# A change to a kernel

A Trainium2 kernel in raw Bass. Each change is traced through the code before it is run; then its result is given, and at the end why.

## The inputs

From the reference program:

~~~python
D_MODEL = 1024
BATCH = 1
SEQ = 512
DEPTH = 2
GRID_W = 64
CTX_LEN = 256
EPS = 1e-6
ADA_SCALE = 0.5
HEAD_DIM = 128
BLOCK = 128
A_Q_HEADS = 8
A_KV_HEADS = 2
A_REP = A_Q_HEADS // A_KV_HEADS
WINDOW = 128
B_Q_HEADS = 8
B_KV_HEADS = 2
B_REP = B_Q_HEADS // B_KV_HEADS
ROPE_THETA = 10000.0
A_Q = A_Q_HEADS * HEAD_DIM
A_KV = A_KV_HEADS * HEAD_DIM
B_Q = B_Q_HEADS * HEAD_DIM
B_KV = B_KV_HEADS * HEAD_DIM
ATTN_SPLITS = [A_Q, A_KV, A_KV, A_Q, B_Q, B_KV, B_KV, B_Q]
ATTN_IN = sum(ATTN_SPLITS)
ATTN_WIDTH = A_Q + B_Q
D_INNER = 2 * D_MODEL
SSM_HEAD_DIM = 64
SSM_HEADS = D_INNER // SSM_HEAD_DIM
SSM_GROUPS = 8
D_STATE = 128
D_CONV = 3
SSM_CHUNK = 128
CONV_DIM = D_INNER + 2 * SSM_GROUPS * D_STATE
SSM_SPLITS = [D_INNER, CONV_DIM, 2 * SSM_HEADS]
SSM_IN = sum(SSM_SPLITS)
kernel_name = "hybrid_ctx_prefix_attn_ssd_backbone"
_drawn_inputs = setup_inputs
def setup_inputs(seed: int = 0) -> dict:
    key = jax.random.key(seed)
    ks = jax.random.split(key, 24)
    na = (DEPTH + 1) // 2
    ns = DEPTH // 2
    nrm = lambda k, shape, scale: jax.random.normal(k, shape, jnp.float32) * scale
    dt0 = jnp.exp(jax.random.uniform(ks[16], (ns, 2, SSM_HEADS), jnp.float32, math.log(1e-3), math.log(1e-1)))
    return {
        "x": nrm(ks[0], (BATCH, SEQ, D_MODEL), 1.0),
        "c": nrm(ks[1], (BATCH, D_MODEL), 1.0),
        "ctx": nrm(ks[2], (BATCH, CTX_LEN, D_MODEL), 1.0),
        "c_ctx": nrm(ks[3], (D_MODEL,), 1.0),
        "w_ada": nrm(ks[4], (DEPTH, D_MODEL, 3 * D_MODEL), ADA_SCALE * D_MODEL ** -0.5),
        "b_ada": nrm(ks[5], (DEPTH, 3 * D_MODEL), 0.01),
        "norm_pre": 1.0 + nrm(ks[6], (DEPTH, D_MODEL), 0.05),
        "norm_post": 1.0 + nrm(ks[7], (DEPTH, D_MODEL), 0.05),
        "attn_w_in": nrm(ks[8], (na, D_MODEL, ATTN_IN), D_MODEL ** -0.5),
        "attn_w_out": nrm(ks[9], (na, ATTN_WIDTH, D_MODEL), ATTN_WIDTH ** -0.5),
        "attn_sink": nrm(ks[10], (na, A_Q_HEADS), 0.5),
        "attn_q_norm": 1.0 + nrm(ks[11], (na, HEAD_DIM), 0.05),
        "attn_k_norm": 1.0 + nrm(ks[12], (na, HEAD_DIM), 0.05),
        "ssm_w_in": nrm(ks[13], (ns, D_MODEL, SSM_IN), D_MODEL ** -0.5),
        "ssm_conv_w": nrm(ks[14], (ns, D_CONV, CONV_DIM), D_CONV ** -0.5),
        "ssm_conv_b": nrm(ks[15], (ns, CONV_DIM), 0.01),
        "ssm_dt_bias": dt0 + jnp.log(-jnp.expm1(-dt0)),
        "ssm_a_log": jnp.log(jax.random.uniform(ks[17], (ns, 2, SSM_HEADS), jnp.float32, 1.0, 16.0)),
        "ssm_d": 1.0 + nrm(ks[18], (ns, SSM_HEADS), 0.1),
        "ssm_norm": 1.0 + nrm(ks[19], (ns, D_INNER), 0.05),
        "ssm_w_out": nrm(ks[20], (ns, D_INNER, D_MODEL), D_INNER ** -0.5),
    }
def setup_inputs(seed=0):
    import zlib
    import numpy as np
    out = dict(_drawn_inputs(seed))
    spreads = {}
    factors = {'b_ada': 2.812,
     'norm_post': 2.793,
     'attn_sink': 8.0,
     'attn_q_norm': 8.0,
     'attn_k_norm': 8.0,
     'ssm_conv_b': 8.0,
     'ssm_d': 4.044,
     'ssm_norm': 4.054}
    for name, (base, spread) in spreads.items():
        noise = np.random.default_rng([zlib.crc32(name.encode()), seed]).standard_normal(out[name].shape)
        drawn = base * np.exp(spread * noise) if base else spread * noise
        out[name] = __import__('jax').numpy.asarray(drawn.astype(out[name].dtype))
    for name, factor in factors.items():
        out[name] = (out[name] * factor).astype(out[name].dtype)
    return out
~~~

## The kernel

This version passes the check below. Parts that the changes do not touch are left out, as marked.

~~~python
import concourse.bass as bass
from concourse import mybir
from contextlib import ExitStack
P = 128
D_MODEL, SEQ, CTX = 1024, 512, 256
TOK = CTX + SEQ
TT = TOK // P
CT = CTX // P
KT = D_MODEL // P
EPS = 1e-6
HEADS = 16
GROUPS = 4
SCALE = P ** -0.5
NR = 4
ADA = 3 * KT
ADA_EARLY = 2 * KT
MASKED = -float(2 ** 100)
SSM_GROUPS = 8
SSM_HEADS = 32
# ... lines 20 to 22 left out
LT = SEQ // P
# ... lines 24 to 37 left out
NROWS = 168
def build(nc, io):
    f32, f32r = mybir.dt.float32, mybir.dt.float32r
    ALU, ACT, AX = mybir.AluOpType, mybir.ActivationFunctionType, mybir.AxisListType
    PE_, V_, A_, G_ = nc.tensor, nc.vector, nc.scalar, nc.gpsimd
    ds = bass.ds
    keep = ExitStack()
    def sbuf(stack, name, shape, dt=f32):
        return stack.enter_context(nc.sbuf_tensor(name, shape, dt))
    def psum(name, shape):
        return keep.enter_context(nc.psum_tensor(name, shape, f32))
    def sem(name):
        return keep.enter_context(nc.semaphore(name))
    def f(ap):
        return ap.bitcast(f32)
    wraw = sbuf(keep, "wraw", [P, NR, KT, P])
    whi = sbuf(keep, "whi", [P, 2, KT, P], f32r)
    wlo = sbuf(keep, "wlo", [P, 2, KT, P], f32r)
    cols = sbuf(keep, "cols", [P, NCOLS])
    ident = sbuf(keep, "ident", [P, P])
    identr = sbuf(keep, "identr", [P, P], f32r)
    ones = sbuf(keep, "ones", [P, P])
    mod = sbuf(keep, "mod", [P, 2 * ADA, 2])
# ... lines 61 to 64 left out
    gain = sbuf(keep, "gain", [P, 2, KT, 2])
    ssq = sbuf(keep, "ssq", [P, 4, 8])
    vvar = sbuf(keep, "vvar", [P, 4, 8])
    rstd = sbuf(keep, "rstd", [P, 4, 8])
    half = sbuf(keep, "half", [P, 8])
    nothing = sbuf(keep, "nothing", [P, 1])
    gcolx = sbuf(keep, "gcolx", [P, 2, KT, 2])
    psL = [psum("psL0", [P, 512]), psum("psL1", [P, 512])]
    psC = psum("psC", [P, 512])
    psS = psum("psS", [P, 1024])
    psT = psum("psT", [P, 1024])
    psV = psum("psV", [P, 512])
# ... lines 77 to 121 left out
    X1 = sbuf(ph, "X1", [P, TT, D_MODEL])
    with ExitStack() as s:
        Yparts = sbuf(s, "Yparts", [P, HEADS, 2, TOK], f32r)
        Yhi, Ylo = Yparts[:, :, 0, :], Yparts[:, :, 1, :]
        Yraw = X1[:, :, :].rearrange("p t d -> p (t d)")[:, 2 * D_MODEL:2 * D_MODEL + 2 * TOK].rearrange(
            "p (a b) -> p a b", a=2)
        Yo = sbuf(s, "Yo", [P, TT, D_MODEL])
# ... lines 129 to 139 stand in the diff
    at = 0
    for name, n in (("U", 3 * TOK + SEQ), ("sz", LT * GW), ("E", DIRS * GH * P), ("y1", 2 * GW), ("y2", GW),
                    ("y3", GW), ("yg", GW)):
        places[name] = x1flat[:, at:at + n]
        at += n
# ... lines 145 to 150 stand in the diff
        acu = sbuf(s, "acu", [P, TT, 2 * SSM_HEADS])
        ahi = sbuf(s, "ahi", [P, TT, 2 * SSM_HEADS], f32r)
        alo = sbuf(s, "alo", [P, TT, 2 * SSM_HEADS], f32r)
        cumT = sbuf(s, "cumT", [P, SEQ], f32r)
        eye2 = sbuf(s, "eye2", [P, 2 * SSM_HEADS])
        gsel = sbuf(s, "gsel", [P, DIRS, GH], f32r)
# ... lines 157 to 166 stand in the diff
        bthi = sbuf(s, "bthi", [P, TT, P], f32r)
        btlo = sbuf(s, "btlo", [P, TT, P], f32r)
# ... lines 169 to 183 left out
        CTH = sbuf(s, "CTH", [P, TOK])
# ... lines 185 to 202 left out
    s_raw_weights_loaded = [sem(f"raw_weights_loaded{i}") for i in range(NR)]
    s_constants_made = sem("constants_made")
    s_weight_hi, s_weight_lo, s_weight_used = sem("weight_hi"), sem("weight_lo"), sem("weight_used")
# ... lines 206 to 209 left out
    s_gain_columns = sem("gain_columns")
    s_sum_of_squares, s_variance, s_rstd = sem("sum_of_squares"), sem("variance"), sem("rstd")
    s_x_normed = sem("x_normed")
    s_x_transposed, s_h_scaled, s_h_hi, s_h_lo = sem("x_transposed"), sem("h_scaled"), sem("h_hi"), sem("h_lo")
# ... lines 214 to 226 left out
    s_out_half, s_out_evacuated, s_out_squares = sem("out_half"), sem("out_evacuated"), sem("out_squares")
    s_gate_columns, s_gate_diag, s_gate_rows_out = sem("gate_columns"), sem("gate_diag"), sem("gate_rows_out")
    s_residual, s_out_stored = sem("residual"), sem("out_stored")
# ... lines 230 to 247 left out
    W_DT = W_OUT0 + 2 * KT
    W_SSM = W_DT + 1
    W_OUT1 = W_SSM + 6 * SSM_GROUPS
    USES_SSM = [n + 2 * KT // NR for n in USES_OUT0]
# ... lines 252 to 275 left out
    def col(name, i=0, n=1):
        a = COLS[name][0] + i
        return cols[:, a:a + n]
    s_x1_stored = sem("x1_stored")
    s_dt_step, s_dt_projected, s_rows_loaded, s_triangles = sem("dt_step"), sem("dt_projected"), sem("rows_loaded"), sem("triangles")
    s_a_split, s_running_sums = sem("a_split"), sem("running_sums")
    s_dt_evacuated = sem("dt_evacuated")
    s_tile_ctx_projected, s_tile_lat_projected = sem("tile_ctx_projected"), sem("tile_lat_projected")
    s_conv_mid_ctx, s_conv_mid_lat = sem("conv_mid_ctx"), sem("conv_mid_lat")
    s_conv_ctx, s_conv_lat, s_conv_tanh, s_conv_done = sem("conv_ctx"), sem("conv_lat"), sem("conv_tanh"), sem("conv_done")
# ... lines 286 to 300 left out
    s_z_weight_used, s_conv_ctx_step, s_conv_lat_step, s_b_tokens_lo, s_halved_columns = (sem("z_weight_used"), sem("conv_ctx_step"), sem("conv_lat_step"),
# ... lines 302 to 304 left out
    dt_x, dt_nx, dt_e, dt_u, dt_l, dt_a = (
        x1flat[:, UEND + i * TT * 2 * SSM_HEADS:UEND + (i + 1) * TT * 2 * SSM_HEADS].rearrange(
# ... lines 307 to 312 stand in the diff
        return ap.unsqueeze(2).broadcast_to([P, n, 2])
    block = keep.enter_context(nc.Block())
    @block.sync
    def _(sp):
        sp.dma_start(csilu[:], io["cvec"]).then_inc(s_small_loaded, 16)
        sp.dma_start(cols[:], io["cols"]).then_inc(s_small_loaded, 16)
# ... lines 319 to 395 left out
        for c in range(NR, 2 * KT):
            if c == KT + NR:
                sp.wait_ge(s_y_lo, HEADS)
                for t in range(TT):
                    sp.dma_start(X1[:, t, :], io["xc"][t]).then_inc(s_x_reloaded, 16)
            sp.wait_ge(s_weight_lo, W_OUT0 + c - NR + 1)
            sp.dma_start(wraw[:, c % NR], io["w_out0"][c]).then_inc(s_raw_weights_loaded[c % NR], 16)
        sp.wait_ge(s_weight_lo, W_OUT0 + 2 * KT)
        sp.dma_start(wraw[:, NR - 1, :, 0:2 * SSM_HEADS], io["w_dt"]).then_inc(s_raw_weights_loaded[NR - 1], 16)
        def tile_load(q, q3):
            sp.wait_ge(s_weight_lo, W_SSM + q - 2 if not (isinstance(q, int) and q < 3) else W_OUT0 + 2 * KT - 3 + q)
# ... lines 407 to 418 stand in the diff
                tile_load(6 * g + 4 + c, (4 + c) % 3)
        def y1_store(g):
            sp.wait_ge(s_y_out, LT * (g + 1))
            sp.wait_ge(s_y1_stored, 16 * g + 16)
            sp.dma_start(io["y1_spill"][g], YT[:]).then_inc(s_y1_stored, 16)
# ... lines 424 to 461 left out
        return None
# ... lines 463 to 469 stand in the diff
        else:
            eng.wait_ge(s_weight_used, OUT_WUSED[layer] + c - c // KT + 1)
    def lat(u, i):
        return u if i == 3 else u[:, CTX:TOK]
# ... lines 474 to 481 left out
    def _(act):
# ... lines 483 to 506 left out
        def h_scaled(k):
# ... lines 508 to 512 left out
            ps = (psS, psT)[k % 2]
# ... lines 514 to 589 left out
        def attention(r, last):
            for s in range(SLOTS + 3):
# ... lines 592 to 627 left out
                if s < SLOTS:
                    lo, hi, a = window(s % BLOCKS, s // BLOCKS < 2)
                    act.wait_ge(s_inv_denominator, n + 1)
                    A_.activation(PR[:, s % 2, a:TOK], PR[:, s % 2, a:TOK], ACT.Copy,
                                  scale=rinv[:, s % 2:s % 2 + 1]).then_inc(s_probs_normed, 1)
# ... lines 633 to 643 left out
        def out_squares(layer, nh, t, yo, junk):
# ... lines 645 to 647 left out
            else:
                act.wait_ge(s_out_half, n + 1)
            if nh or t:
                act.wait_ge(s_out_squares, n)
            A_.activation(junk[:], yo[:, t, 0:512] if nh == 0 else tok_bank[t], ACT.Square,
                          accum_out=ssq[:, 1 + nh, t:t + 1]).then_inc(s_out_squares, 1)
        def x_squares(t):
# ... lines 655 to 661 stand in the diff
            for c in range(KT):
                if 2 <= nh * KT + c and not (nh == 1 and c < 2):
                    out_hi(nh * KT + c)
                if nh == 0:
# ... lines 666 to 674 left out
                if nh == 0 and c in (5, 7):
                    v = (c - 5) // 2
                    act.wait_ge(s_gate_diag_used, KT * (v + 1))
                    A_.activation(grow[:, v, :], psT[:, :], ACT.Copy).then_inc(s_gate_rows_out, 1)
            if nh == 0:
                out_hi(KT)
# ... lines 681 to 736 stand in the diff
        for i in range(STEPS):
            A_.activation(TAB[:, R_DEC + i, 0:SSM_HEADS], cT[:, FWD[i], 0:SSM_HEADS], ACT.Exp)
            last = A_.activation(TAB[:, R_DEC + i, SSM_HEADS:H2_], cT[:, BWD[i], SSM_HEADS:H2_], ACT.Exp)
# ... lines 740 to 749 stand in the diff
            if not first:
# ... lines 751 to 767 stand in the diff
            act.wait_ge(s_y_gated1, LT * g + c + 1)
            A_.activation(y1[:, 0:GW], yg, ACT.Square, accum_out=yss[:, 0:1]).then_inc(s_y_squares, 1)
        def y_norm(g, c):
            act.wait_ge(s_y_rstd, LT * g + c + 1)
            A_.activation(ynm[:], yg, ACT.Copy, scale=yrs[:, 0:1]).then_inc(s_y_normed, 1)
        def y_out(g, c):
# ... lines 774 to 777 left out
            for i in range(2):
                last = A_.activation(YT[:, i, c * P:(c + 1) * P], psV[:, i * P:(i + 1) * P], ACT.Copy,
                                     scale=gnorm[:, i:i + 1])
# ... lines 781 to 892 left out
        for nh in range(2):
# ... lines 894 to 914 left out
    def _(dve):
# ... lines 916 to 933 left out
            V_.scalar_tensor_tensor(gain[:, 0, k, :], mod[:, KT + k, :], scale1[:, k:k + 1], col("pre", k).broadcast_to([P, 2]),
                                    ALU.add, ALU.mult).then_inc(s_gain_columns, 1)
# ... lines 936 to 940 left out
        def weight_lo(w, par, slot):
            dve.wait_ge(s_weight_hi, made(w) if isinstance(w, int) else w + 1)
            hi, lo = weight_buffers(w // 2 if isinstance(w, int) else w, par)
            V_.tensor_tensor(lo, wraw[:, slot], f(hi), ALU.subtract).then_inc(s_weight_lo, 1)
# ... lines 945 to 1116 left out
        def gate_columns(layer):
            n = 2 - layer
            V_.tensor_tensor(gcolx[:, layer, :, 0:n], mod[:, layer * ADA + 2 * KT:layer * ADA + 3 * KT, 0:n],
                             col("post", layer * KT, KT).unsqueeze(2).broadcast_to([P, KT, n]), ALU.mult).then_inc(s_gate_columns, 1)
# ... lines 1121 to 1135 left out
        def out_first_half(layer, yo):
# ... lines 1137 to 1140 left out
            dve.wait_ge(s_out_squares, OUT_HALF[layer] + n)
            V_.tensor_scalar(ssq[:, 3, 0:n], ssq[:, 1, 0:n], 1.0 / D_MODEL, EPS, ALU.mult, ALU.add).then_inc(s_variance, 1)
            dve.wait_ge(s_variance, OUT_VAR[layer] + 1)
        def out_variance(layer, t):
            dve.wait_ge(s_out_squares, OUT_HALF[layer] + OUT_TILES[layer] + t + 1)
# ... lines 1146 to 1152 stand in the diff
                                    ALU.mult).then_inc(s_residual, 1)
        def out_added(layer, t, x, yo):
            dve.wait_ge(s_residual, OUT_RES[layer] + 2 * t + 1)
            V_.tensor_tensor(x[:, t, :], x[:, t, :], yo[:, t, :], ALU.add).then_inc(s_residual, 1)
        def norm_variance(t0, t1):
# ... lines 1158 to 1200 stand in the diff
            dve.wait_ge(s_conv_tanh, 4 * g + i + 1)
# ... lines 1202 to 1207 stand in the diff
        V_.tensor_tensor(dt_x, psT[:, 0:TT * H2_].rearrange("p (t h) -> p t h", t=TT), rows_b(rows1[:, H2_:2 * H2_]),
                         ALU.add).then_inc(s_dt_step, 1)
# ... lines 1210 to 1212 left out
        V_.tensor_scalar(dt_u, dt_e, 1.0, None, ALU.add).then_inc(s_dt_step, 1)
# ... lines 1214 to 1221 left out
        V_.scalar_tensor_tensor(dt_x, dt_x, 0.0, dt_l, ALU.max, ALU.add).then_inc(s_dt_correction, 1)
# ... lines 1223 to 1225 left out
        V_.tensor_copy(TAB[:, R_D, 0:SSM_HEADS], rows1[:, 2 * H2_:2 * H2_ + SSM_HEADS])
        V_.memset(TAB[:, R_D, SSM_HEADS:H2_], 0.0)
# ... lines 1228 to 1234 stand in the diff
        dve.wait_ge(s_dt_step, 7)
        V_.tensor_tensor(TAB[:, R_LOG:R_LOG + LT, :], dt_u[:, CT:TT, :], acu[:, CT:TT, :], ALU.subtract)
        dve.wait_ge(s_running_sums, 4)
        for i in range(STEPS):
            V_.tensor_tensor(TAB[:, R_WE + i, 0:SSM_HEADS], dt_l[:, FWD[i], 0:SSM_HEADS], dt_x[:, FWD[i], 0:SSM_HEADS],
                             ALU.mult)
            last = V_.tensor_tensor(TAB[:, R_WE + i, SSM_HEADS:H2_], dt_l[:, BWD[i], SSM_HEADS:H2_],
# ... lines 1242 to 1252 stand in the diff
            dve.wait_ge(s_y_squares, LT * g + c + 1)
            V_.tensor_scalar(yvv[:, 0:1], yss[:, 0:1], 0.25 / GW, EPS, ALU.mult, ALU.add).then_inc(s_y_variance, 1)
# ... lines 1255 to 1262 left out
        def decay_sum(g, c):
            dve.wait_ge(s_decays, LT * g + c + 1)
            V_.tensor_tensor(Wm[:], E[:, 0:GH * P], E[:, GH * P:2 * GH * P], ALU.add).then_inc(s_decays_summed, 1)
# ... lines 1266 to 1269 left out
                             cbs[:, c * P:(c + 1) * P].unsqueeze(1).broadcast_to([P, GH, P]), ALU.mult).then_inc(s_cb_decayed, 1)
# ... lines 1271 to 1279 stand in the diff
            dve.wait_ge(s_triangles, TRI_STEPS + 1)
            if not last:
                group_taps(G)
# ... lines 1283 to 1392 left out
    def _(pool):
# ... lines 1394 to 1398 left out
        G_.affine_select(out=ident[:], in_=ident[:], compare_op=ALU.not_equal, fill=1.0, base=0,
                         pattern=[[-1, P]], channel_multiplier=1).then_inc(s_constants_made, 1)
        pool.wait_ge(s_constants_made, 3)
        G_.tensor_copy(identr[:], ident[:]).then_inc(s_constants_made, 1)
        def inv_sqrt(dst, src, n, done):
            G_.tensor_tensor(dst, src, half[:, 0:n], ALU.pow).then_inc(done, 1)
        def weight_lo(w, par, slot):
            pool.wait_ge(s_weight_hi, w + 1)
            G_.tensor_tensor(wlo[:, par], wraw[:, slot], f(whi[:, par]), ALU.subtract).then_inc(s_weight_lo, 1)
# ... lines 1408 to 1424 left out
        def attention(r, last):
            for s in range(SLOTS + 3):
# ... lines 1427 to 1432 left out
                if not skip(hs := due(s, 7, 8)):
                    weight_lo(W_HEAD0 + 2 * (GROUPS * r + hs + 2) + 1, 1, 1)
        pool.wait_ge(s_weight_lo, W_HEAD0 + 4)
        with pool.Fori(0, HEADS // GROUPS - 1) as r:
            attention(r, False)
# ... lines 1438 to 1457 stand in the diff
        for d in range(DIRS):
            sign = 1 - 2 * d
            for base, fill, dst in ((ones[:], 0.0, trir[:, d, :]), (None, MASKED, negr[:, d, :])):
                if base is None:
                    pool.wait_ge(s_triangles, n)
                    G_.memset(tri, 0.0).then_inc(s_triangles, 1)
# ... lines 1464 to 1466 left out
                G_.affine_select(out=tri, in_=base, compare_op=ALU.is_ge, fill=fill, base=0, pattern=[[sign, P]],
                                 channel_multiplier=-sign).then_inc(s_triangles, 1)
                pool.wait_ge(s_triangles, n + 1)
# ... lines 1470 to 1476 stand in the diff
        def per_head(ap, n):
# ... lines 1478 to 1501 left out
        def weighted(g, i):
            if i >= 2:
                pool.wait_ge(s_x_weighted_lo, STEPS * g + i - 1)
            for d, u in ((0, FWD[i]), (1, BWD[i])):
                done = G_.tensor_tensor(by_head(xw[:, i % 2, d * GW:(d + 1) * GW], HD), by_head(xt[:, u, :], HD),
# ... lines 1507 to 1520 left out
    def _(pe):
        def mm3(out, a_hi, a_lo, b_hi, b_lo, start, stop):
            PE_.matmul(out, a_hi, b_hi, start=start, stop=False, skip_group_check=True)
            PE_.matmul(out, a_hi, b_lo, start=False, stop=False, skip_group_check=True)
            return PE_.matmul(out, a_lo, b_hi, start=False, stop=stop, skip_group_check=True)
# ... lines 1526 to 1558 left out
        def tile_ready(w):
            n = made(w) if isinstance(w, int) else w + 1
            pe.wait_ge(s_weight_hi, n)
            pe.wait_ge(s_weight_lo, n)
# ... lines 1563 to 1666 left out
        def values(r, pair):
# ... lines 1668 to 1675 left out
            if q:
                b = 2 * q
                (lo0, hi0, a0), (lo1, hi1, a1) = window(b, hs < 2), window(b + 1, hs < 2)
                slot = lambda kt, lo, a: a // P + kt - lo
# ... lines 1680 to 1694 left out
        def next_part(r, s, h, last):
            hs = min(s // BLOCKS, GROUPS - 1)
            if last and hs == GROUPS - 1:
                return
            e, w = GROUPS + GROUPS * r + hs + 1, W_HEAD0 + 2 * (GROUPS * r + hs + 1)
            at = 2 * (s - hs * BLOCKS) + h
            if hs < GROUPS - 1:
                i0, i1 = 8 * at, 8 * at + 8
            else:
                i0, i1 = (6 * at, 6 * at + 6) if at < 12 else (72 + 12 * ((at - 12) // 2), 72 + 12 * ((at - 12) // 2) + 12)
                if at >= 12 and h == 1:
                    return
            kind, part, i0 = i0 // 48, i0 // 24 % 2, i0 % 24
            i1 = i0 + (8 if hs < GROUPS - 1 else 6 if at < 12 else 12)
            if i0 == 0 and part == 0:
                tile_ready(w + kind)
                ctx_bank_free(e, kind)
            if i0 == 0 and part == 1:
                lat_bank_free(e, kind)
            project(e, kind, part, i0, i1, w + kind, ((s_q_ctx_proj, s_g_ctx_proj), (s_q_lat_proj, s_g_lat_proj))[part][kind])
        def attention(r, last):
            for s in range(SLOTS + 2):
# ... lines 1717 to 1725 stand in the diff
                if (h := due(s, 4, 5)) is not None and not (last and h == GROUPS - 1) and (h + 1) % GROUPS >= 2:
# ... lines 1727 to 1745 left out
        for nh in range(2):
            for c in range(KT - 2 * nh):
# ... lines 1748 to 1768 left out
                if nh == 0 and c in (4, 6):
# ... lines 1770 to 1772 left out
                    for k in range(KT):
                        pe.wait_ge(s_gate_diag, v * KT + k + 1)
                        last = PE_.matmul(psT[:, k * P:(k + 1) * P], ones[:], dg[:, k, :], start=True,
# ... lines 1776 to 1804 stand in the diff
                                  start=j == 0, stop=j == 3 * KT - 1, skip_group_check=True)
            if k1 == 3 * KT:
                last.then_inc((s_tile_ctx_projected, s_tile_lat_projected)[part], 1)
        def tile_start(g, i, part, w, first):
            if part == 0 or i == 3:
                tile_ready(w)
            if part == 0:
                if not (first and i == 0):
                    pe.wait_ge(s_conv_ctx, 3 * g + i)
            elif not (first and i < 2):
                pe.wait_ge(s_conv_lat, 4 * g + i - 1)
# ... lines 1816 to 1822 stand in the diff
                PE_.matmul(cF[:, :, h], trir[:, d, :], alo[:, :, h], start=False, stop=True, skip_group_check=True)
            PE_.matmul(psS[:, 0:TT * H2_], onesr[:], ahi[:].rearrange("p t h -> p (t h)"), start=True, stop=False,
# ... lines 1825 to 1841 stand in the diff
                    last.then_inc(s_sum_rows, 1)
        pe.wait_ge(s_sum_rows, 3)
# ... lines 1844 to 1850 left out
        def z(half, cs):
            for c in cs:
                q = slice((CT + c) * P, (CT + c + 1) * P)
                for kk in range(KT // 2):
                    k = half * KT // 2 + kk
                    slot = (1, 0)[half]
# ... lines 1857 to 1865 left out
        def ssd(g, last_group):
            G = g + 1
            def next_part(p):
                if last_group:
                    return
                i, part = ((0, 0), (0, 1), (1, 0), (1, 1), (2, 0), (2, 1), (3, 1))[p // 2]
                if p % 2 == 0:
                    tile_start(G, i, part, W_SSM + 6 + 6 * g + i, False)
                project1(G, i, part, 12 * (p % 2), 12 * (p % 2) + 12, (1, 0, 1, 0)[i])
            def log_decays(c):
# ... lines 1876 to 1880 left out
                for d in range(DIRS):
                    bank = psT[:, d * 512:(d + 1) * 512]
# ... lines 1883 to 1957 left out
        for nh in range(2):
# ... lines 1959 to 1983 left out
def kernel(**inputs):
# ... lines 1985 to 2028 left out
    rows = [a["w_ada"][l].T.reshape(-1, P, KT, P) for l in range(2)]
# ... lines 2030 to 2050 left out
    io = {k[3:]: nc.dram_tensor(k, v.shape, f32, kind="ExternalInput").ap() for k, v in arrays.items()}
    io["out"] = nc.dram_tensor("out", (LT, P, D_MODEL), f32, kind="ExternalOutput").ap()
    io["y_spill"] = nc.dram_tensor("y_spill", (HEADS, P, TOK), f32, kind="Internal").ap()
    io["x1_spill"] = nc.dram_tensor("x1_spill", (LT, P, D_MODEL), f32, kind="Internal").ap()
    io["y1_spill"] = nc.dram_tensor("y1_spill", (SSM_GROUPS, P, 2, SEQ), f32, kind="Internal").ap()
# ... lines 2056 to 2058 left out
~~~

## The check

Each version is built for the chip and then run in the instruction-level simulator with its race detector on. The run must end, and the outputs must be finite and agree with the reference within bounds. A version can fail by a data race, a semaphore race, a deadlock, NaN or inf, wrong values, a read of memory that it has not written, or a refusal by the build. The simulator fills memory that was never written with NaN and refuses most reads of bytes that still belong to an earlier tile. The race detector takes semaphore waits and drains, with what follows from them, as order. Queue order serves between TensorE's matmuls and transposes, except in the row-tile case below; on another engine it does not order a compute instruction's write after an earlier compute instruction's read, whatever the distance. It also counts as data races, when nothing orders them, two engines on one PSUM bank and 32-partition quadrant, reads included; two matmuls from different row tiles of one tiling mode into one bank and quadrant; and two Pool instructions in which different Q7 cores both read or both write the same 16 partitions, the cores being counted from each operand's start partition. A wait on an engine's compute instruction covers its earlier compute instructions. Most reads of SBUF or PSUM bytes last written under another tensor's name are refused, padding included.

## Change 1, to the kernel above

~~~diff
--- before.py
+++ after.py
@@ -129,11 +129,18 @@
         grow = sbuf(s, "grow", [P, 2, D_MODEL])
         dg = sbuf(s, "dg", [P, KT, P])
         junk1 = sbuf(s, "junk1", [P, 512])
+        XNc = sbuf(s, "XNc", [P, CT, D_MODEL])
+        dthi = sbuf(s, "dthi", [P, KT, 2 * SSM_HEADS], f32r)
+        dtlo = sbuf(s, "dtlo", [P, KT, 2 * SSM_HEADS], f32r)
+        HSc = Yo[:, 0:2, :].rearrange("p t d -> p (t d)").rearrange("p (k c) -> p k c", k=KT)
+        HSl = Yo[:, 2, :].rearrange("p (a b) -> p a b", a=2)
     h1hi = sbuf(ph, "h1hi", [P, KT, TOK], f32r)
     h1lo = sbuf(ph, "h1lo", [P, KT, TOK], f32r)
     with ExitStack() as s:
-        XN = sbuf(s, "XN", [P, TT, D_MODEL])
-        HS1 = sbuf(s, "HS1", [P, 2, TOK])
+        first_columns = sbuf(s, "first_columns", [P, 8, 256])
+        XNl = sbuf(s, "XNl", [P, LT, D_MODEL])
+    def xn(t):
+        return XNc[:, t, :] if t < CT else XNl[:, t - CT, :]
     x1flat = X1[:, :, :].rearrange("p t d -> p (t d)")
     places = {}
     UEND = 3 * TOK + SEQ
@@ -145,6 +152,10 @@
     U, sz, E, y1, y2, y3, yg = places.values()
     U = [U[:, i * TOK:min((i + 1) * TOK, 3 * TOK + SEQ)] for i in range(4)]
     with ExitStack() as s:
+        convh = sbuf(s, "convh", [P, 4 * 32])
+        normh = sbuf(s, "normh", [P, 16])
+        gtap = sbuf(s, "gtap", [P, 4, 4])
+        gnorm = sbuf(s, "gnorm", [P, 2])
         rows1 = sbuf(s, "rows1", [P, NROWS - 8])
         TAB = sbuf(s, "TAB", [P, TAB_ROWS, 2 * SSM_HEADS])
         GP = sbuf(s, "GP", [P, TAB_ROWS, DIRS, GH])
@@ -157,10 +168,6 @@
         trir = sbuf(s, "trir", [P, DIRS, P], f32r)
         onesr = sbuf(s, "onesr", [P, P], f32r)
         negr = sbuf(s, "negr", [P, DIRS, P], f32r)
-        convh = sbuf(s, "convh", [P, 4 * 32])
-        normh = sbuf(s, "normh", [P, 16])
-        gtap = sbuf(s, "gtap", [P, 4, 4])
-        gnorm = sbuf(s, "gnorm", [P, 2])
         xt = sbuf(s, "xt", [P, TT, GW])
         xthi = sbuf(s, "xthi", [P, LT, GW], f32r)
         xtlo = sbuf(s, "xtlo", [P, LT, GW], f32r)
@@ -307,6 +314,10 @@
             "p (t h) -> p t h", t=TT) for i in range(6))
     ybank = (psS[:, 0:512], psS[:, 512:1024])
     cbs = thz[:, 512:1024]
+    def h1_ctx_bank(k):
+        return (psT[:, 0:512], psT[:, 512:1024], psL[0], psL[1])[k // 2][:, CTX * (k % 2):CTX * (k % 2 + 1)]
+    def h1_lat_bank(k):
+        return (psS, psT)[k // 2 % 2][:, 512 * (k % 2):512 * (k % 2 + 1)]
     def tap(j, i):
         return gtap[:, j, i:i + 1]
     def bcast2(ap, n):
@@ -407,12 +418,12 @@
             sp.dma_start(wraw[:, q3], io["w_ssm"][q]).then_inc(s_raw_weights_loaded[q3], 16)
         tile_load(0, 0)
         tile_load(1, 1)
+        sp.wait_ge(s_out_half, TT + 1)
+        sp.dma_start(rows1[:], io["rows"][8:NROWS].partition_broadcast(P)).then_inc(s_rows_loaded, 16)
         sp.wait_ge(s_residual, 2 * TT)
         for t in range(LT):
             sp.dma_start(io["x1_spill"][t], X1[:, CT + t, :]).then_inc(s_x1_stored, 16)
         tile_load(2, 2)
-        sp.wait_ge(s_h_lo, KT + KT)
-        sp.dma_start(rows1[:], io["rows"][8:NROWS].partition_broadcast(P)).then_inc(s_rows_loaded, 16)
         tile_load(3, 0)
         def group_loads(g, last):
             for c in range(2 if last else 6):
@@ -463,7 +474,10 @@
     OUT_TILES = (TT, LT)
     OUT_HALF, OUT_YO, OUT_WUSED = (0, 2 * TT), (0, TT), (0, 2 * KT - 3)
     OUT_VAR, OUT_RSTD, OUT_RES = (1, TT + 4), (1, TT + 3), (0, 2 * TT)
-    NORM_BATCHES = ((0, 4), (4, TT))
+    NORM_BATCHES = ((0, CT), (CT, TT))
+    NORM_BETWEEN = 4
+    def nth_norm(layer, t):
+        return t + int(layer == 0 and t >= NORM_BETWEEN)
     def chunk_done(eng, layer, c):
         if c in (KT - 1, 2 * KT - 2, 2 * KT - 1):
             eng.wait_ge(s_out_half, OUT_HALF[layer] + OUT_TILES[layer] * (c // KT + 1))
@@ -655,7 +669,10 @@
             act.wait_ge(s_residual, 2 * t + 2)
             if t:
                 act.wait_ge(s_sum_of_squares, TT + t)
-            A_.activation(psT[:, :], X1[:, t, :], ACT.Square, accum_out=ssq[:, 0, t:t + 1]).then_inc(s_sum_of_squares, 1)
+            A_.activation(xn(t), X1[:, t, :], ACT.Square, accum_out=ssq[:, 0, t:t + 1]).then_inc(s_sum_of_squares, 1)
+        def x_normed(t):
+            act.wait_ge(s_rstd, TT if t < CT else TT + 3)
+            A_.activation(xn(t), X1[:, t, :], ACT.Copy, scale=rstd[:, 2, t:t + 1]).then_inc(s_x_normed, 1)
         def out_hi(c):
             weight_hi((W_OUT0 + c) // 2, c % 2, c % NR, USES_OUT0[c % NR] + c // NR + 1)
         for nh in range(2):
@@ -681,56 +698,73 @@
                 out_hi(KT + 1)
             for t in range(TT):
                 out_squares(0, nh, t, Yo, junk1)
+                if nh == 1 and t == TT - 1:
+                    x_normed(1)
                 if nh == 1 and t >= 2:
                     x_squares(t - 2)
-        x_squares(TT - 2)
-        act.wait_ge(s_out_half, 2 * TT)
-        for b, (t0, t1) in enumerate(NORM_BATCHES):
-            act.wait_ge(s_rstd, TT + 2 + b)
-            for t in range(t0, t1):
-                A_.activation(XN[:, t, :], X1[:, t, :], ACT.Copy, scale=rstd[:, 2, t:t + 1]).then_inc(s_x_normed, 1)
-            if b == 0:
-                x_squares(TT - 1)
+                if nh == 1 and t == 2:
+                    act.wait_ge(s_raw_weights_loaded[NR - 1], 16 * (USES_SSM[NR - 1] + 1))
+                    A_.activation(dthi[:], wraw[:, NR - 1, :, 0:2 * SSM_HEADS], ACT.Copy).then_inc(s_weight_hi, 1)
+                if nh == 1 and t == TT - 2:
+                    x_normed(0)
         H2_ = 2 * SSM_HEADS
         def ssm_hi(q, q3, q2):
             act.wait_ge(s_raw_weights_loaded[q3], 16 * (USES_SSM[q3] + 1) + 16 * q)
             A_.activation(whi[:, q2], wraw[:, q3], ACT.Copy).then_inc(s_weight_hi, 1)
-        act.wait_ge(s_raw_weights_loaded[NR - 1], 16 * (USES_SSM[NR - 1] + 1))
-        chunk_done(act, 0, 2 * KT - 2)
-        A_.activation(whi[:, 0, :, 0:H2_], wraw[:, NR - 1, :, 0:H2_], ACT.Copy).then_inc(s_weight_hi, 1)
-        chunk_done(act, 0, 2 * KT - 1)
+        def conv_ctx(g, i, bank=psC):
+            act.wait_ge(s_tile_ctx_projected, 3 * g + i + 1)
+            A_.activation(U[i][:, 0:CTX], bank[:, 0:CTX], ACT.Identity, bias=tap(3, i),
+                          scale=tap(1, i)).then_inc(s_conv_mid_ctx, 1)
+        def conv_lat(g, i):
+            act.wait_ge(s_tile_lat_projected, 4 * g + i + 1)
+            A_.activation(lat(U[i], i), psL[i % 2][:, :], ACT.Identity, bias=tap(3, i),
+                          scale=tap(1, i)).then_inc(s_conv_mid_lat, 1)
+        def h1_ctx(half):
+            act.wait_ge(s_x_transposed, KT + half + 1)
+            for k in range(half * KT // 2, (half + 1) * KT // 2):
+                last = A_.activation(HSc[:, k, :], h1_ctx_bank(k), ACT.Identity, bias=mod[:, ADA + k, 1:2],
+                                     scale=gain[:, 1, k, 1:2])
+            last.then_inc(s_h_scaled, 1)
+        def h1_lat(k):
+            act.wait_ge(s_x_transposed, KT + 2 + k + 1)
+            if k >= 2:
+                act.wait_ge(s_h_lo, KT + 2 + k - 1)
+            A_.activation(HSl[:, k % 2, :], h1_lat_bank(k), ACT.Identity, bias=mod[:, ADA + k, 0:1],
+                          scale=gain[:, 1, k, 0:1]).then_inc(s_h_scaled, 1)
+        act.wait_ge(s_gain_columns, KT + 1)
+        h1_ctx(0)
+        x_squares(TT - 2)
+        h1_ctx(1)
+        x_squares(TT - 1)
+        act.wait_ge(s_out_half, 2 * TT)
         ssm_hi(0, 0, 1)
-        act.wait_ge(s_gain_columns, KT + 1)
+        ssm_hi(0, 1, 0)
+        for t in range(CT, TT):
+            x_normed(t)
+        act.wait_ge(s_halved_columns, 3)
+        conv_ctx(0, 0, psC)
         for k in range(KT):
-            act.wait_ge(s_x_transposed, KT + k + 1)
-            if k >= 2:
-                act.wait_ge(s_h_lo, KT + k - 1)
-            ps = (psS, psT)[k % 2]
-            A_.activation(HS1[:, k % 2, 0:CTX], ps[:, 0:CTX], ACT.Identity, bias=mod[:, ADA + k, 1:2],
-                          scale=gain[:, 1, k, 1:2])
-            A_.activation(HS1[:, k % 2, CTX:TOK], ps[:, CTX:TOK], ACT.Identity, bias=mod[:, ADA + k, 0:1],
-                          scale=gain[:, 1, k, 0:1]).then_inc(s_h_scaled, 1)
+            h1_lat(k)
+            if k == KT // 2 - 1:
+                conv_ctx(0, 1, psV[:, CTX:2 * CTX])
         act.wait_ge(s_dt_projected, 1)
-        A_.activation(CTH[0:H2_, 0:CTX], psC[0:H2_, 0:CTX], ACT.Copy)
-        A_.activation(CTH[0:H2_, CTX:TOK], psL[0][0:H2_, :], ACT.Copy).then_inc(s_dt_evacuated, 1)
-        ssm_hi(0, 1, 0)
+        act.wait_ge(s_x_transposed, KT + 2 + KT)
+        act.wait_ge(s_conv_ctx, 2)
+        A_.activation(CTH[0:H2_, 0:CTX], psV[0:H2_, 0:CTX], ACT.Copy)
+        A_.activation(CTH[0:H2_, CTX:TOK], psL[1][0:H2_, :], ACT.Copy).then_inc(s_dt_evacuated, 1)
+        conv_lat(0, 0)
+        ssm_hi(0, 2, 1)
         act.wait_ge(s_dt_step, 2)
         A_.activation(dt_e, dt_nx, ACT.Exp).then_inc(s_dt_step, 1)
         act.wait_ge(s_dt_step, 4)
         A_.activation(dt_l, dt_u, ACT.Ln).then_inc(s_dt_step, 1)
         act.wait_ge(s_rows_loaded, 16)
         A_.activation(rows1[:, 0:H2_], rows1[:, 0:H2_], ACT.Exp).then_inc(s_dt_step, 1)
-        def conv_ctx(g, i):
-            act.wait_ge(s_tile_ctx_projected, 3 * g + i + 1)
-            A_.activation(U[i][:, 0:CTX], psC[:, 0:CTX], ACT.Identity, bias=tap(3, i),
-                          scale=tap(1, i)).then_inc(s_conv_mid_ctx, 1)
         act.wait_ge(s_a_split, 1)
         A_.activation(ahi[:], dt_a, ACT.Copy).then_inc(s_a_split, 1)
-        act.wait_ge(s_halved_columns, 3)
-        conv_ctx(0, 0)
         A_.activation(dt_u, dt_u, ACT.Ln).then_inc(s_dt_step, 1)
         act.wait_ge(s_running_sums, 1)
-        cF = psL[1][:, 0:TT * H2_].rearrange("p (t h) -> p t h", t=TT)
+        cF = psV[:, 0:TT * H2_].rearrange("p (t h) -> p t h", t=TT)
         cT = psS[:, 0:TT * H2_].rearrange("p (t h) -> p t h", t=TT)
         A_.activation(acu[:], cF, ACT.Copy)
         A_.activation(TAB[:, R_EA:R_EA + LT, :], cF[:, CT:TT, :], ACT.Exp)
@@ -740,10 +774,6 @@
         last.then_inc(s_running_sums, 1)
         act.wait_ge(s_running_sums, 3)
         A_.activation(dt_l, dt_nx, ACT.Exp).then_inc(s_running_sums, 1)
-        def conv_lat(g, i):
-            act.wait_ge(s_tile_lat_projected, 4 * g + i + 1)
-            A_.activation(lat(U[i], i), psL[i % 2][:, :], ACT.Identity, bias=tap(3, i),
-                          scale=tap(1, i)).then_inc(s_conv_mid_lat, 1)
         def conv_tanh(g, i, first=False):
             act.wait_ge(s_conv_lat, 4 * g + i + 1)
             act.wait_ge(s_conv_ctx, 3 * g + min(i, 2) + 1)
@@ -751,17 +781,18 @@
                 act.wait_ge(s_conv_done, 4 * g + i)
             A_.activation(CTH[:, 0:SEQ if i == 3 else TOK], U[i], ACT.Tanh).then_inc(s_conv_tanh, 1)
         for i in range(4):
-            if 0 < i < 3:
+            if i == 2:
                 conv_ctx(0, i)
-            conv_lat(0, i)
-            if i < 2:
-                ssm_hi(0 if i == 0 else 1, (2 + i) % 3, (1 + i) % 2)
+            if i:
+                conv_lat(0, i)
+            if i == 1:
+                ssm_hi(1, 0, 0)
             elif i == 2:
                 ssm_hi(1, 1, 1)
-            else:
+            elif i == 3:
                 ssm_hi(1, 2, 0)
             conv_tanh(0, i, first=i == 0)
-            if i == 1:
+            if i == 3:
                 act.wait_ge(s_sum_rows, 1)
                 A_.activation(cumT[0:H2_, :], psT[0:H2_, 0:SEQ], ACT.Copy).then_inc(s_sum_rows, 1)
         def squares(g, c):
@@ -1146,7 +1177,7 @@
             V_.scalar_tensor_tensor(vvar[:, 1 + 2 * layer, t:t + 1], ssq[:, 2, t:t + 1], 1.0 / D_MODEL, ssq[:, 3, t:t + 1],
                                     ALU.mult, ALU.add).then_inc(s_variance, 1)
         def out_scaled(layer, t, yo, gate_row):
-            dve.wait_ge(s_rstd, OUT_RSTD[layer] + t + 1)
+            dve.wait_ge(s_rstd, OUT_RSTD[layer] + nth_norm(layer, t) + 1)
             r = rstd[:, 1 + 2 * layer, t:t + 1]
             V_.scalar_tensor_tensor(yo[:, t, 0:512], yo[:, t, 0:512], r, gate_row[:, 0:512], ALU.mult, ALU.mult)
             V_.scalar_tensor_tensor(yo[:, t, 512:1024], tok_bank[t], r, gate_row[:, 512:1024], ALU.mult,
@@ -1158,43 +1189,52 @@
             dve.wait_ge(s_sum_of_squares, TT + t1)
             V_.tensor_scalar(vvar[:, 2, t0:t1], ssq[:, 0, t0:t1], 1.0 / D_MODEL, EPS, ALU.mult, ALU.add).then_inc(s_variance, 1)
         out_first_half(0, Yo)
+        V_.scalar_tensor_tensor(gain[:, 1], mod[:, ADA + KT:ADA + 2 * KT, :], 1.0, bcast2(col("pre", KT, KT), KT),
+                                ALU.add, ALU.mult).then_inc(s_gain_columns, 1)
+        gate_columns(1)
         dve.wait_ge(s_gate_rows_out, 2)
         dve.wait_ge(s_x_reloaded, 16 * TT)
         out_variance(0, 0)
         for t in range(TT):
+            if t == NORM_BETWEEN - 1:
+                norm_variance(*NORM_BATCHES[0])
             out_scaled(0, t, Yo, grow[:, int(t < CT), :])
             if t < TT - 1:
                 out_variance(0, t + 1)
-            else:
-                norm_variance(*NORM_BATCHES[0])
+            if t == 1:
+                dve.wait_ge(s_weight_hi, W_DT + 1)
+                dve.wait_ge(s_weight_lo, W_DT)
+                V_.tensor_tensor(dtlo[:], wraw[:, NR - 1, :, 0:2 * SSM_HEADS], f(dthi[:]), ALU.subtract).then_inc(s_weight_lo, 1)
             out_added(0, t, X1, Yo)
-        norm_variance(*NORM_BATCHES[1])
-        V_.scalar_tensor_tensor(gain[:, 1], mod[:, ADA + KT:ADA + 2 * KT, :], 1.0, bcast2(col("pre", KT, KT), KT),
-                                ALU.add, ALU.mult).then_inc(s_gain_columns, 1)
-        gate_columns(1)
-        for k in range(KT):
-            dve.wait_ge(s_h_scaled, KT + k + 1)
-            V_.tensor_copy(h1hi[:, k, :], HS1[:, k % 2, :]).then_inc(s_h_hi, 1)
-            dve.wait_ge(s_h_hi, KT + k + 1)
-            V_.tensor_tensor(h1lo[:, k, :], HS1[:, k % 2, :], f(h1hi[:, k, :]), ALU.subtract).then_inc(s_h_lo, 1)
-        dve.wait_ge(s_h_lo, KT + KT)
         V_.tensor_scalar(convh[:], cols[:, COLS["conv_w"][0]:COLS["conv_b"][1]], 0.5, None, ALU.mult).then_inc(s_halved_columns, 1)
         V_.tensor_scalar(normh[:], col("ssm_norm", 0, 16), 0.5, None, ALU.mult).then_inc(s_halved_columns, 1)
         def group_taps(g):
             at = convh[:].rearrange("p (j b g) -> p j b g", j=4, b=4)
             V_.tensor_copy(gtap[:, :, 0:2], convh[:].rearrange("p (j b) -> p j b", j=4)[:, :, ds(2 * g, 2)])
             V_.tensor_copy(gtap[:, :, 2:4], at[:, :, 2:4, ds(g, 1)].rearrange("p j b g -> p j (b g)")).then_inc(s_halved_columns, 1)
-        dve.wait_ge(s_halved_columns, 2)
-        group_taps(0)
         H2_ = 2 * SSM_HEADS
+        def ssm_weight_lo(w, par, slot):
+            dve.wait_ge(s_weight_hi, w + 1)
+            V_.tensor_tensor(wlo[:, par], wraw[:, slot], f(whi[:, par]), ALU.subtract).then_inc(s_weight_lo, 1)
+        def h1_ctx_split(half):
+            k = slice(half * KT // 2, (half + 1) * KT // 2)
+            dve.wait_ge(s_h_scaled, KT + half + 1)
+            V_.tensor_copy(h1hi[:, k, 0:CTX], HSc[:, k, :]).then_inc(s_h_hi, 1)
+            dve.wait_ge(s_h_hi, KT + half + 1)
+            V_.tensor_tensor(h1lo[:, k, 0:CTX], HSc[:, k, :], f(h1hi[:, k, 0:CTX]), ALU.subtract).then_inc(s_h_lo, 1)
+        def h1_lat_split(k):
+            dve.wait_ge(s_h_scaled, KT + 2 + k + 1)
+            V_.tensor_copy(h1hi[:, k, CTX:TOK], HSl[:, k % 2, :]).then_inc(s_h_hi, 1)
+            dve.wait_ge(s_h_hi, KT + 2 + k + 1)
+            V_.tensor_tensor(h1lo[:, k, CTX:TOK], HSl[:, k % 2, :], f(h1hi[:, k, CTX:TOK]), ALU.subtract).then_inc(s_h_lo, 1)
         def outer_taps(g, i, u, ps, n, mid, step, done, k):
             dve.wait_ge(mid, k + 1)
             V_.scalar_tensor_tensor(u[:, 1:n], ps[:, 0:n - 1], tap(0, i), u[:, 1:n], ALU.mult, ALU.add).then_inc(step, 1)
             dve.wait_ge(step, k + 1)
             V_.scalar_tensor_tensor(u[:, 0:n - 1], ps[:, 1:n], tap(2, i), u[:, 0:n - 1], ALU.mult,
                                     ALU.add).then_inc(done, 1)
-        def taps_ctx(g, i):
-            outer_taps(g, i, U[i], psC, CTX, s_conv_mid_ctx, s_conv_ctx_step, s_conv_ctx, 3 * g + i)
+        def taps_ctx(g, i, bank=psC):
+            outer_taps(g, i, U[i], bank, CTX, s_conv_mid_ctx, s_conv_ctx_step, s_conv_ctx, 3 * g + i)
         def taps_lat(g, i):
             outer_taps(g, i, lat(U[i], i), psL[i % 2], SEQ, s_conv_mid_lat, s_conv_lat_step, s_conv_lat, 4 * g + i)
         def silu(g, i):
@@ -1202,6 +1242,18 @@
             V_.scalar_tensor_tensor(U[i], CTH[:, 0:SEQ if i == 3 else TOK], 1.0, U[i], ALU.add, ALU.mult).then_inc(s_conv_done, 1)
         def rows_b(ap):
             return ap.unsqueeze(1).broadcast_to([P, TT, H2_])
+        h1_ctx_split(0)
+        norm_variance(*NORM_BATCHES[1])
+        h1_ctx_split(1)
+        ssm_weight_lo(W_SSM, 1, 0)
+        dve.wait_ge(s_halved_columns, 2)
+        group_taps(0)
+        for k in range(KT):
+            h1_lat_split(k)
+            if k == KT // 2 - 1:
+                taps_ctx(0, 0)
+            if k == KT - 2:
+                taps_ctx(0, 1, psV[:, CTX:2 * CTX])
         dve.wait_ge(s_rows_loaded, 16)
         dve.wait_ge(s_x1_stored, 16 * LT)
         dve.wait_ge(s_dt_projected, 2)
@@ -1228,7 +1280,7 @@
         V_.scalar_tensor_tensor(dt_a, dt_x, -1.0, rows_b(rows1[:, 0:H2_]), ALU.mult, ALU.mult).then_inc(s_a_split, 1)
         dve.wait_ge(s_a_split, 2)
         V_.tensor_tensor(alo[:], dt_a, f(ahi[:]), ALU.subtract).then_inc(s_a_split, 1)
-        taps_ctx(0, 0)
+        taps_lat(0, 0)
         dve.wait_ge(s_running_sums, 2)
         V_.tensor_tensor(dt_nx, psS[:, 0:TT * H2_].rearrange("p (t h) -> p t h", t=TT), acu[:],
                          ALU.subtract).then_inc(s_running_sums, 1)
@@ -1242,11 +1294,12 @@
                                     dt_x[:, BWD[i], SSM_HEADS:H2_], ALU.mult)
         last.then_inc(s_running_sums, 1)
         for i in range(4):
-            if 0 < i < 3:
+            if i == 2:
                 taps_ctx(0, i)
-            taps_lat(0, i)
+            if i:
+                taps_lat(0, i)
             silu(0, i)
-            if i == 1:
+            if i == 3:
                 dve.wait_ge(s_sum_rows, 2)
                 V_.tensor_tensor(cumT[H2_:2 * H2_, :], psT[0:H2_, 0:SEQ], f(cumT[0:H2_, :]), ALU.subtract).then_inc(s_sum_rows, 1)
         def variance1(g, c):
@@ -1271,9 +1324,6 @@
         def cb_lo(g, c):
             dve.wait_ge(s_cb_decayed_hi, LT * g + c + 1)
             V_.tensor_tensor(Mlo[:], Mf[:], f(Mhi[:]), ALU.subtract).then_inc(s_cb_decayed_lo, 1)
-        def ssm_weight_lo(w, par, slot):
-            dve.wait_ge(s_weight_hi, w + 1)
-            V_.tensor_tensor(wlo[:, par], wraw[:, slot], f(whi[:, par]), ALU.subtract).then_inc(s_weight_lo, 1)
         def ssd(g, last):
             G = g + 1
             w = W_SSM + 6 + 6 * g
@@ -1438,20 +1488,22 @@
         attention(HEADS // GROUPS - 1, True)
         for w in range(W_OUT0 + 2, W_OUT0 + 2 * KT):
             weight_lo(w, w % 2, (w - W_OUT0) % NR)
+        def norm_rstd(b):
+            t0, t1 = NORM_BATCHES[b]
+            pool.wait_ge(s_variance, (TT + 1, TT + 4)[b])
+            inv_sqrt(rstd[:, 2, t0:t1], vvar[:, 2, t0:t1], t1 - t0, s_rstd)
         def out_rstd(layer):
             for t in range(OUT_TILES[layer]):
-                pool.wait_ge(s_variance, OUT_VAR[layer] + t + 2)
+                if layer == 0 and t == NORM_BETWEEN:
+                    norm_rstd(0)
+                pool.wait_ge(s_variance, OUT_VAR[layer] + nth_norm(layer, t) + 2)
                 inv_sqrt(rstd[:, 1 + 2 * layer, t:t + 1], vvar[:, 1 + 2 * layer, t:t + 1], 1, s_rstd)
         out_rstd(0)
-        for b, (t0, t1) in enumerate(NORM_BATCHES):
-            pool.wait_ge(s_variance, TT + 3 + b)
-            inv_sqrt(rstd[:, 2, t0:t1], vvar[:, 2, t0:t1], t1 - t0, s_rstd)
+        norm_rstd(1)
         H2_ = 2 * SSM_HEADS
-        pool.wait_ge(s_weight_hi, W_DT + 1)
-        G_.tensor_tensor(wlo[:, 0, :, 0:H2_], wraw[:, NR - 1, :, 0:H2_], f(whi[:, 0, :, 0:H2_]),
-                         ALU.subtract).then_inc(s_weight_lo, 1)
-        weight_lo(W_SSM, 1, 0)
-        pool.wait_ge(s_h_lo, KT + KT)
+        pool.wait_ge(s_weight_lo, W_SSM + 1)
+        weight_lo(W_SSM + 1, 0, 1)
+        pool.wait_ge(s_x_transposed, KT + 2 + KT)
         G_.tensor_copy(onesr[:], ones[:]).then_inc(s_triangles, 1)
         tri = xt[:, 0, 0:P]
         n = 1
@@ -1470,7 +1522,7 @@
                 G_.tensor_copy(dst, tri).then_inc(s_triangles, 1)
                 n += 2
         G_.tensor_tensor(eye2[:], ident[:, 0:H2_], ident[:, H2_:2 * H2_], ALU.add).then_inc(s_triangles, 1)
-        for q in range(1, 6):
+        for q in range(2, 6):
             weight_lo(W_SSM + q, (W_SSM + q) % 2, q % 3)
         def by_head(ap, n):
             return ap.rearrange("p (h x) -> p h x", x=n)
@@ -1717,9 +1769,9 @@
                 hs, b = s // BLOCKS, s % BLOCKS
                 if s < SLOTS:
                     scores(r, s)
+                next_part(r, s, 0, last)
                 if s >= 3 and s % 2 and s < SLOTS:
                     values(r, (s - 3) // 2)
-                next_part(r, s, 0, last)
                 if 1 <= s <= SLOTS:
                     transposes(r, s - 1)
                 next_part(r, s, 1, last)
@@ -1776,29 +1828,18 @@
                                           stop=True, skip_group_check=True)
                         last.then_inc(s_gate_diag_used, 1)
         tail(0, W_OUT0 + 2 * KT - 2, Yhi, Ylo)
-        pe.wait_ge(s_x_normed, TT + TT)
-        for k in range(KT):
-            ps = (psS, psT)[k % 2]
-            if k >= 2:
-                pe.wait_ge(s_h_scaled, KT + k - 1)
-            for t in range(TT):
-                last = PE_.transpose(ps[:, t * P:(t + 1) * P], XN[:, t, k * P:(k + 1) * P], ident[:])
+        pe.wait_ge(s_x_normed, TT + CT)
+        for half in range(2):
+            for k in range(half * KT // 2, (half + 1) * KT // 2):
+                for t in range(CT):
+                    last = PE_.transpose(h1_ctx_bank(k)[:, t * P:(t + 1) * P], xn(t)[:, k * P:(k + 1) * P], ident[:])
             last.then_inc(s_x_transposed, 1)
         H2_ = 2 * SSM_HEADS
-        tile_ready(W_DT)
-        for out, toks in ((psC[0:H2_, 0:CTX], slice(0, CTX)), (psL[0][0:H2_, :], slice(CTX, TOK))):
-            for k in range(KT):
-                pe.wait_ge(s_h_lo, KT + k + 1)
-                last = mm3(out, whi[:, 0, k, 0:H2_], wlo[:, 0, k, 0:H2_], h1hi[:, k, toks], h1lo[:, k, toks], k == 0,
-                           k == KT - 1)
-        last.then_inc(s_dt_projected, 1)
-        pe.wait_ge(s_dt_evacuated, 1)
-        for t in range(TT):
-            last = PE_.transpose(psT[:, t * H2_:(t + 1) * H2_], CTH[0:H2_, t * P:(t + 1) * P], ident[0:H2_, 0:H2_])
-        last.then_inc(s_dt_projected, 1)
-        def project1(g, i, part, k0, k1, q2):
+        def dt_part(k, out, toks):
+            return mm3(out, dthi[:, k, :], dtlo[:, k, :], h1hi[:, k, toks], h1lo[:, k, toks], k == 0, k == KT - 1)
+        def project1(g, i, part, k0, k1, q2, ctx=psC):
             toks = slice(0, CTX) if part == 0 else slice(CTX, TOK)
-            out = psC[:, 0:CTX] if part == 0 else psL[i % 2][:, :]
+            out = ctx[:, 0:CTX] if part == 0 else psL[i % 2][:, :]
             for j in range(k0, k1):
                 k, m = divmod(j, 3)
                 last = PE_.matmul(out, (whi, whi, wlo)[m][:, q2, k, :], (h1hi, h1lo, h1hi)[m][:, k, toks],
@@ -1816,7 +1857,7 @@
         def running_sums():
             pe.wait_ge(s_a_split, 3)
             pe.wait_ge(s_triangles, TRI_STEPS)
-            cF = psL[1][:, 0:TT * H2_].rearrange("p (t h) -> p t h", t=TT)
+            cF = psV[:, 0:TT * H2_].rearrange("p (t h) -> p t h", t=TT)
             for d in range(DIRS):
                 h = slice(d * SSM_HEADS, (d + 1) * SSM_HEADS)
                 PE_.matmul(cF[:, :, h], trir[:, d, :], ahi[:, :, h], start=True, stop=False, skip_group_check=True)
@@ -1825,17 +1866,47 @@
                        skip_group_check=True)
             PE_.matmul(psS[:, 0:TT * H2_], onesr[:], alo[:].rearrange("p t h -> p (t h)"), start=False, stop=True,
                        skip_group_check=True).then_inc(s_running_sums, 1)
-        for i in range(4):
+        def x_lat_transposes(k):
+            if k >= 4:
+                pe.wait_ge(s_h_scaled, KT + 2 + k - 3)
+            for t in range(LT):
+                last = PE_.transpose(h1_lat_bank(k)[:, t * P:(t + 1) * P], xn(CT + t)[:, k * P:(k + 1) * P], ident[:])
+            last.then_inc(s_x_transposed, 1)
+        tile_ready(W_DT)
+        pe.wait_ge(s_residual, 2 * TT - 1)
+        for k in range(KT):
+            pe.wait_ge(s_h_lo, KT + 2 * k // KT + 1)
+            dt_part(k, psV[0:H2_, 0:CTX], slice(0, CTX))
+        tile_ready(W_SSM)
+        project1(0, 0, 0, 0, 3 * KT, W_SSM % 2)
+        pe.wait_ge(s_x_normed, TT + TT)
+        pe.wait_ge(s_h_scaled, KT + 2)
+        for k in range(4):
+            x_lat_transposes(k)
+        tile_ready(W_SSM + 1)
+        project1(0, 1, 0, 0, 3 * KT, (W_SSM + 1) % 2, psV[:, CTX:2 * CTX])
+        for k in range(KT):
+            pe.wait_ge(s_h_lo, KT + 2 + k + 1)
+            last = dt_part(k, psL[1][0:H2_, :], slice(CTX, TOK))
+            if k == KT - 1:
+                last.then_inc(s_dt_projected, 1)
+            project1(0, 0, 1, 3 * k, 3 * k + 3, W_SSM % 2)
+            if k + 4 < KT:
+                x_lat_transposes(k + 4)
+        pe.wait_ge(s_dt_evacuated, 1)
+        for t in range(TT):
+            last = PE_.transpose(psT[:, t * H2_:(t + 1) * H2_], CTH[0:H2_, t * P:(t + 1) * P], ident[0:H2_, 0:H2_])
+        last.then_inc(s_dt_projected, 1)
+        for i in range(1, 4):
             for part in range(2):
-                if i == 3 and part == 0:
+                if i == 3 and part == 0 or i == 1 and part == 0:
                     continue
                 tile_start(0, i, part, W_SSM + i, True)
-                if i == 1 and part == 1:
+                project1(0, i, part, 0, 3 * KT, (W_SSM + i) % 2)
+                if i == 2 and part == 1:
+                    running_sums()
+                if i == 3 and part == 1:
                     pe.wait_ge(s_running_sums, 2)
-                project1(0, i, part, 0, 3 * KT, (W_SSM + i) % 2)
-                if i == 0 and part == 1:
-                    running_sums()
-                if i == 1 and part == 1:
                     pe.wait_ge(s_dt_step, 1)
                     for t in range(LT):
                         last = PE_.transpose(psT[0:H2_, t * P:(t + 1) * P], acu[:, CT + t, :], ident[:])
~~~

### Trace

1. Hunks in order.
- Layer-0 scope gains `XNc`, `dthi`, `dtlo`; `HSc`, `HSl` are views of `Yo`. `XN`/`HS1` become `first_columns` plus `XNl`.
- `convh`, `normh`, `gtap`, `gnorm` move to the front of the SSM scope.
- `h1_ctx_bank` (psT, psL0, psL1) and `h1_lat_bank` (psS, psT) are new.
- SP: the `rows1` load now follows `s_out_half >= TT + 1`.
- `NORM_BATCHES` becomes (0,2),(2,6); `nth_norm` is new.
- ACT: `x_squares` writes `xn(t)`; `x_normed`, `h1_ctx`, `h1_lat` are new; dt evacuation reads psV and psL1; `cF` moves to psV.
- DVE: variance order, `dtlo`, split functions and taps are reordered.
- Pool: `norm_rstd`, weight splits; triangles wait on `s_x_transposed`.
- PE: `next_part` precedes `values`; transposes and projections are interleaved.

2. Layout. All three scopes start after `X1`. Per partition: `Yparts` 16·2·768·4 = 98304 B, `Yo` 98304..122880, `grow` ..131072, `dg` ..135168, `junk1` ..137216, `XNc` ..145408, `dthi` ..147456, `dtlo` ..149504. `h1hi`, `h1lo` take 0..49152, over `Yparts`. `first_columns` covers 49152..57344, `XNl` 57344..73728, still over `Yparts`. In the SSM scope `convh` to `gnorm` take about 704 B and `rows1` 640 B, inside `first_columns`. The layer-0 scope grows by 12288 B; the total cannot be formed from the printed lines.

3. Does the moved `rows1` load overwrite live `Yparts`? `rows1` sits near 49856..50496. Each head takes 6144 B, so these bytes are head 8 (49152..55296), hi part. Read in isolation, `s_out_half >= 7` means only the first tile of the second half is done. PE in `nh == 1` runs `c` over `range(KT - 2)`, chunks 8..13, then `tail(0, W_OUT0 + 2*KT - 2, ...)`. `OUT_WUSED` 13 = 16 − 3 and `chunk_done` show that chunks 7, 14, 15 signal through `s_out_half`. So value 7 arrives in the tail, where chunks 14 and 15 are still being read for tiles 1..5. With 16 chunks in two column halves and 16 heads to contract, each chunk holds two heads: half `nh`, chunk c covers heads 2c and 2c+1. The tail then reads heads 12..15, bytes 73728..98304. Head 8 is read at c = 4, before the tail, and the wait on a PE instruction covers earlier ones. `XNl` ends at exactly 73728, which matches this layout. The tail body is left out; the printed sizes close the suspicion. The removed wait `s_h_lo >= 16` guarded old `XN`, no longer there.

4. `s_variance`. Base 1, `out_first_half` 2, `out_variance` 0..3 give 3,4,5,6 (3 is issued at t = 2). At t = 3 `norm_variance(0,2)` gives 7, then variances 4, 5 give 8, 9, the second norm gives 10. Pool waits 1+t+2 = 3..6, `norm_rstd(0)` waits 7, t = 4, 5 wait 8, 9, `norm_rstd(1)` waits 10. These agree. `s_rstd`: base 1, tiles 0..3 give 2..5, norm 6, tiles 7, 8, norm 9. `out_scaled` waits 2..5, 7, 8; `x_normed` waits 6 and 9, matching.

5. Cycle check. ACT: `out_squares(3)`, `x_squares(1)` needs residual 4 (DVE t = 1, needing only squares ≤ 2 and the `dthi` copy issued at t = 2 after `x_squares(0)`, which needs residual 2). DVE t = 3 waits `s_sum_of_squares >= 8`, met. ACT t = 4: `x_squares(2)`, `x_normed(0)` waits rstd 6, which needs variance 7 only. No cycle forms. `xn(0)` is written twice; the chain squares → variance → rstd orders them.

6. `dthi` increments `s_weight_hi` to W_DT+1. The previous ACT hi is chunk 15, count W_DT, if issued earlier in the c loop (`out_hi(nh*KT + c)`), which holds. DVE waits `s_weight_lo >= W_DT` before adding its increment, so Pool's last precedes it. `ssm_weight_lo(W_SSM)` gives W_SSM+1 after hi W_SSM+1; Pool waits W_SSM+1 before the next. But are the two DVE increments ordered? Waits on `s_residual` follow `dtlo` on later DVE instructions and cover it.

7. PE ctx transposes write psT, psL0, psL1 after `s_x_normed >= 8`. Are those banks free? `x_normed(1)` is issued after `out_squares(5)`, and it comes with rstd 6, hence variance 7, issued by DVE at t = 3 before `out_scaled(3)`. ACT had also waited residual 6 in `x_squares(2)`. So ordered: `out_scaled` of tiles 0..2 only. `out_scaled` 3, 4, 5 read `tok_bank[t]` unordered against these transposes. The definition of `tok_bank` is left out. Eight banks exist, six hold tokens, psT was the junk and gate target, so the token banks are psL0, psL1, psC, psS twice, psV in some order. The layer-1 order in declaration, psL0 and psL1 first, fits tiles 0, 1; PE waits residual 11 before psV and psC. No printed line shows a clash.

8. `HSc` overwrites `Yo[:, 0:2]`, read by `out_added` 0, 1; ACT waited residual 4 and later 8. `HSl` is `Yo[:, 2]`, covered by residual 6. Same tensor name, so reads are legal. `h1hi` writes over `Yparts` follow `s_x_transposed`, after the tail on PE. `XNl` writes follow `s_out_half >= 12`. `x_squares(2)` writes `XNl` earlier, after `out_squares(4)` waits `s_out_half` 11, clear of heads 12..15 by step 3.

9. `conv_ctx(0,0)` writes `U[0][0:256]` = `X1` tile 0; the second writes 768..1024, tile 0 too. Tile 0 is not spilled and its readers finished earlier. `conv_lat(0,0)` writes 256..768, also tile 0. `CTH` and the triangle buffers lie past `XNl` or over it; both writers wait `s_x_transposed >= 18`. Whether `CTH`, `xt` reach `dthi` or `HSl` depends on sizes left out; ACT waited `s_dt_projected`, Pool's wait implies only `s_h_scaled >= 14`. Old `Yo` at 98304 lies far past Pool's early tiles unless `TAB`/`GP` are large.

10. psV sharing. dt ctx accumulates in columns 0:256, finished before `project1` starts columns 256:512 with `start=True`; bits clear, data stay. ACT reads 256:512 after tile_ctx 2; DVE follows `s_conv_mid_ctx`; ACT's dt copy waits `s_conv_ctx >= 2`. `running_sums` follows `s_dt_evacuated`. psL1: dt lat follows `s_h_scaled >= 10`; `tile_start(0,1,1)` is first with i < 2, yet `s_dt_evacuated` was waited. psL0 likewise freed by count 10. psT dt transposes: `h1_lat(7)` reads psT before the evacuation copy on ACT, covered. Lat transposes k = 4 wait h_scaled 11 (k = 0 read); bank k=4 is psS[0:512], matching.

11. Late order. `running_sums` now follows tile 2 lat. `tile_start(0,2,0)` waits `s_conv_ctx` 2, met; `tile_start(0,2,1)` waits `s_conv_lat >= 1`: DVE `taps_lat(0,0)` precedes its `s_running_sums` wait, met. But `tile_ready(W_SSM+2)` needs hi from `ssm_hi(0,2,1)`, before ACT's running-sums wait, and Pool's lo, met. That hi overwrites `whi[:,1]` after `conv_lat(0,0)` waited tile_lat 1, closing PE's reads. Tile 3 waits `s_conv_lat` 2 and hi `ssm_hi(1,0,0)` after `conv_lat(0,1)`, both after the sums. `ssm_hi(1,1,1)` follows `conv_lat(0,2)`. `dt` scratch in `X1` waits `s_x1_stored`; `conv_lat(0,1)` comes after that through `s_dt_step`.

12. The attention swap moves PE instructions only; the bodies of `values` and the bank-free waits are left out.

13. Forecast. Counts agree and no printed line leaves a pair unordered. The riskiest new access is the ctx transposes into psL0/psL1 beside `out_scaled`, closed for tiles 0..2 by `x_squares(2)`'s residual wait. A pass is expected, with a race the main remaining risk.

Verdict before the run: it passes the check (chance of passing: 62 in 100).

### Result

The version passed the check. It also gave the right result on a Trainium2 chip.

## Why change 1 passed

A near version failed with a data race:

~~~text
PsumBankConflict: PSUM bank conflict (core 0): Activation READ(psV) and the earlier DVE READ(psV) both use PSUM bank 7, partitions 0-31, and nothing orders them: the earlier instruction is DVE instruction #929 and engine Activation is only synchronized with DVE instructions through #927.
[cut]
~~~

From that version to this one:

~~~diff
--- before.py
+++ after.py
@@ -750,4 +750,5 @@
         act.wait_ge(s_dt_projected, 1)
         act.wait_ge(s_x_transposed, KT + 2 + KT)
+        act.wait_ge(s_conv_ctx, 2)
         A_.activation(CTH[0:H2_, 0:CTX], psV[0:H2_, 0:CTX], ACT.Copy)
         A_.activation(CTH[0:H2_, CTX:TOK], psL[1][0:H2_, :], ACT.Copy).then_inc(s_dt_evacuated, 1)
@@ -1252,5 +1253,6 @@
             if k == KT // 2 - 1:
                 taps_ctx(0, 0)
-        taps_ctx(0, 1, psV[:, CTX:2 * CTX])
+            if k == KT - 2:
+                taps_ctx(0, 1, psV[:, CTX:2 * CTX])
         dve.wait_ge(s_rows_loaded, 16)
         dve.wait_ge(s_x1_stored, 16 * LT)
~~~

The weakest place is `psV`, one PSUM bank that now holds two results: the dt context projection in `psV[0:H2_, 0:CTX]` and tile 1's context projection in `psV[:, CTX:2 * CTX]`. The Trainium skill, "PSUM — Partial Sum Buffer", states that two engines on one bank and quadrant collide, read against read and on disjoint columns too. The check counts the same.

DVE reads columns 256:512 in `taps_ctx(0, 1, psV[:, CTX:2 * CTX])`, whose second instruction raises `s_conv_ctx` to 2. ACT reads columns 0:256 into `CTH`, behind `act.wait_ge(s_conv_ctx, 2)`.

The near version lacked that wait and issued the taps after the `h1_lat_split` loop. ACT's latest order to DVE then came through `s_dt_projected`, which follows PE's wait for `s_h_lo >= 18`. The message's #927 is likely that last split, #929 likely the second tap, and the `CTH` copy is the one printed ACT read of `psV` that nothing ordered against the taps. Bank 7 matches `psV` in declaration order.

The move to `k == KT - 2` closes the pair a second time: the taps now precede `h1_lat_split(7)`, and by the check's rule a wait on an engine's compute instruction covers its earlier compute instructions. Either edit alone should suffice (not run).

Before the change, that copy read `psC` and `psL[0]`, and PE projected tile 0 only after `s_dt_evacuated`.

The trace in hindsight. Step 10 decided it: "ACT's dt copy waits `s_conv_ctx >= 2`" is the line the near version lacked. It missed the second cover through `s_h_lo` 18, and step 13 ranked the context transposes above `psV` as the riskiest access.

Step 3 inferred two heads per chunk from sizes, with the tail body left out. Step 7 guessed the order of `tok_bank`. Step 9 (placement of `CTH` and `xt`) and step 12 (`values`, bank-free waits) rested on left-out lines. The pass with the race detector on settles these doubts for the check, as well as the space total left open in step 2.

To carry over. When a change packs a second result into free columns of a PSUM bank, list every ACT, DVE and PE access to that bank and find a semaphore chain between each pair on different engines and a shared quadrant, reads included.
